# A change to a kernel

A Trainium2 kernel in raw Bass. Each change is traced through the code before it is run; then its result is given, and at the end why.

## The inputs

From the reference program:

~~~python
D_MODEL = 1024
BATCH = 1
SEQ = 512
DEPTH = 2
CHUNK = 64
Q_BLOCK = 128
N_MIXERS = 2
FOX_HEADS = 16
FOX_HEAD_DIM = D_MODEL // FOX_HEADS
HGRN_EXPAND = 128
HGRN_HEADS = D_MODEL // HGRN_EXPAND
HGRN_HEAD_DIM = HGRN_EXPAND
D_FF = -(-8 * D_MODEL // (3 * 256)) * 256
N_FOX = (DEPTH + 1) // 2
N_HGRN = DEPTH // 2
EPS = 1e-6
NORM_EPS = 1e-6
SB_HEADS = 8
SB_HEAD_DIM = 64
SB_WIDTH = SB_HEADS * SB_HEAD_DIM
POOL_WINDOWS = (2, 4, 8, 16)
POOL_GROUPS = len(POOL_WINDOWS)
POOL_WIDTH = D_MODEL - SB_WIDTH
POOL_GROUP_DIM = POOL_WIDTH // POOL_GROUPS
EVEN_IN_WIDTH = 3 * SB_WIDTH + POOL_WIDTH
EVEN_MIX_WIDTH = SB_WIDTH + POOL_WIDTH
GLA_HEADS = 4
GLA_KEY_WIDTH = D_MODEL // 2
GLA_VALUE_WIDTH = D_MODEL
GLA_KEY_DIM = GLA_KEY_WIDTH // GLA_HEADS
GLA_VALUE_DIM = GLA_VALUE_WIDTH // GLA_HEADS
GLA_GATE_RANK = 16
GLA_TAU = 16.0
ODD_IN_WIDTH = 2 * GLA_KEY_WIDTH + 2 * GLA_VALUE_WIDTH + GLA_GATE_RANK
FFN_HIDDEN = 2816
CONV_WIDTH = 3
N_EVEN = (DEPTH + 1) // 2
def setup_inputs(seed=0):
    out = dict(first_inputs(seed))
    for name, value in second_inputs(seed + 1).items():
        if name != "x":
            out[name + "_2"] = value
    return out
def setup_inputs(seed=0):
    import zlib
    import numpy as np
    out = dict(_drawn_inputs(seed))
    spreads = {}
    factors = {'hgrn_gnorm': 4.157,
     'mix_norm_even_2': 6.95,
     'sb_q_gain_2': 8.0,
     'sb_k_gain_2': 8.0,
     'mix_norm_odd_2': 5.328,
     'gla_b_a_2': 32.794,
     'gla_o_gain_2': 24.482,
     'ffn_norm_2': 5.411,
     'ffn_conv_b_2': 8.0}
    for name, (base, spread) in spreads.items():
        noise = np.random.default_rng([zlib.crc32(name.encode()), seed]).standard_normal(out[name].shape)
        drawn = base * np.exp(spread * noise) if base else spread * noise
        out[name] = __import__('jax').numpy.asarray(drawn.astype(out[name].dtype))
    for name, factor in factors.items():
        out[name] = (out[name] * factor).astype(out[name].dtype)
    return out
~~~

## The kernel

This version passes the check below. Parts that the changes do not touch are left out, as marked.

~~~python
from contextlib import ExitStack, contextmanager
import concourse.bass as bass
import numpy as np
from concourse import mybir
F32 = mybir.dt.float32
F32R = mybir.dt.float32r
U32 = mybir.dt.uint32
ACT = mybir.ActivationFunctionType
ALU = mybir.AluOpType
AX_X = mybir.AxisListType.X
P = 128
T = 512
TT = T // P
# ... lines 14 to 16 left out
FT = FF // P
# ... lines 18 to 27 left out
SB_DIM = 64
# ... lines 29 to 37 left out
        self.name, self.first, self.count, self.size = name, first, count, size
def plan_phases():
    ph, at = {}, 0
    for name, count, size in (
        ("fox_v", 8, IN_UNIT), ("fox_qk", 16, IN_UNIT), ("fox_out", 8, IN_UNIT),
        ("up0", 2 * FT, IN_UNIT), ("down0", 2 * DT, DOWN_UNIT),
        ("hgrn_v", 8, IN_UNIT), ("hgrn_g", 8, IN_UNIT), ("hgrn_qf", 16, IN_UNIT), ("hgrn_out", 8, IN_UNIT),
        ("up1", 2 * FT, IN_UNIT), ("down1", 2 * DT, DOWN_UNIT),
        ("sb_v", 4, IN_UNIT), ("sb_qk", 4, IN_UNIT), ("sb_mix", 8, IN_UNIT), ("sb_out", 8, IN_UNIT),
# ... lines 47 to 78 left out
def build(nc, io, stop=8):
    phases, n_units = plan_phases()
    order = list(phases)
    last_phase = OUT_PHASE[stop - 1]
    order = order[:order.index(last_phase) + 1]
    n_units = phases[last_phase].first + phases[last_phase].count
    following = {a: phases[b] for a, b in zip(order, order[1:])}
    with ExitStack() as ctx:
        sems = {}
        SHARED = {
# ... lines 89 to 95 left out
        def sem(name):
            name = SHARED.get(name, (name,))[0]
            if name not in sems:
                sems[name] = ctx.enter_context(nc.semaphore(name))
            return sems[name]
        CREDITED = ()
        def wait(eng, name, value):
            if isinstance(value, int) and value < 1:
                return
            of, base = SHARED.get(name, (name, 0))
            eng.wait_ge(sem(name), value + base + (of in CREDITED))
        LINE = 512
        place = [(nc.sbuf_base + LINE - 1) // LINE * LINE]
        def fixed(name, shape, dt=F32, at=None):
            size = 4 * int(np.prod(shape[1:]))
            offset = place[0] if at is None else at
# ... lines 112 to 124 left out
        ident = fixed("ident", [P, P])
# ... lines 126 to 136 left out
        class Region:
            def __init__(self, tag):
                self.tag, self.at = tag, arena
            def take(self, name, shape, dt=F32, at=None):
                size = 4 * int(np.prod(shape[1:]))
                offset = self.at if at is None else at
                if at is None:
                    self.at += (size + 31) // 32 * 32
                    assert self.at <= arena_end, (self.tag, name, self.at - arena_end)
                t = nc.alloc_sbuf_tensor_at(f"{self.tag}_{name}", shape, dt, offset=offset)
                return t
        ps = [ctx.enter_context(nc.psum_tensor(f"bank{i}", [P, T], F32)) for i in range(8)]
# ... lines 149 to 338 left out
        def act_rstd(act, q, bank, cols_of=slice(0, T), before=0):
# ... lines 340 to 344 left out
        def dve_rstd_columns(s):
            for tt in range(TT):
                sl = slice(tt * P, (tt + 1) * P)
# ... lines 348 to 374 left out
        def act_enter(act, s, values=None, middle=None):
# ... lines 376 to 428 left out
                nc.scalar.activation(out, out, ACT.Copy, scale=rstd_col[:, tt:tt + 1]).then_inc(sem("tokens_out"), 1)
# ... lines 430 to 448 left out
        def dve_enter(dve, s, middle=None, second=None):
# ... lines 450 to 541 left out
        def last_act(act, s, u):
# ... lines 543 to 546 left out
            def copied(n, done):
                nc.scalar.activation(y[:, i, HALVES[n]], ps[LAST_BANKS[s][n]][:, HALVES[n]], ACT.Copy,
                                     scale=cols[:, g:g + 1]).then_inc(sem(done), 1)
# ... lines 550 to 684 left out
        def act_ffn(act, s):
            f = s // 2
            act_enter(act, s)
            def up_body(j, u, last):
                for p in range(2):
# ... lines 690 to 697 left out
                    else:
                        m = FT * (f - 2) + ft
                        cb = COL[f"conv{f - 2}"]
                        for half, buf in enumerate((silu[:, p, :], conv_g[:])):
# ... lines 702 to 704 left out
                            nc.scalar.activation(buf, ps[up_bank(j, 2 * p + half)][:], ACT.Identity,
                                                 bias=cols[:, bass.ds(cb + 6 * FT + idx, 1)],
                                                 scale=cols[:, bass.ds(cb + 4 * FT + idx, 1)]).then_inc(sem("tap_ready"), 1)
# ... lines 708 to 713 left out
                    nc.scalar.activation(a_hi[:, ft, :], gated[:, p, :], ACT.Copy).then_inc(sem("ahi_ready"), 1)
# ... lines 715 to 723 left out
        def dve_ffn(dve, s):
# ... lines 725 to 727 left out
            def low_part(ft, p):
                dve.wait_ge(sem("ahi_ready"), FT * f + ft + 1)
                nc.vector.tensor_tensor(a_lo[:, ft, :], gated[:, p, :], a_hi[:, ft, :].bitcast(F32),
                                        ALU.subtract).then_inc(sem("a_ready"), 1)
            def up_body(j, u, last):
                for p in range(2):
# ... lines 734 to 736 left out
                    def scale(half):
# ... lines 738 to 743 left out
                    def taps(half, buf):
# ... lines 745 to 748 left out
                        nc.vector.scalar_tensor_tensor(buf[:, 1:T], bank[:, 0:T - 1],
                                                       cols[:, bass.ds(cb + 2 * FT + idx, 1)], buf[:, 1:T],
                                                       ALU.mult, ALU.add).then_inc(sem("tap1_ready"), 1)
                        dve.wait_ge(sem("tap1_ready"), 2 * m + half + 1)
                        nc.vector.scalar_tensor_tensor(buf[:, 2:T], bank[:, 0:T - 2],
                                                       cols[:, bass.ds(cb + idx, 1)], buf[:, 2:T],
                                                       ALU.mult, ALU.add).then_inc(sem("conv_ready"), 1)
# ... lines 756 to 869 left out
        F.at = at_pt
# ... lines 871 to 884 left out
        ROWS = [slice(0, 64), slice(64, P)]
# ... lines 886 to 913 left out
        def values_pe(v, pt, bank=7):
# ... lines 915 to 924 left out
        def pe_fox(pe):
# ... lines 926 to 932 left out
            pe.wait_ge(sem("tokens_out"), 4)
# ... lines 934 to 938 left out
            pe.wait_ge(sem("tokens_out"), 8)
# ... lines 940 to 997 left out
        def act_fox(act):
            def gate_split():
                act.wait_ge(sem("cols_loaded"), 32)
                act.wait_ge(sem("gate_loaded"), 16)
                nc.scalar.activation(sixteens(gate_hi), gate_eight(), ACT.Copy).then_inc(sem("fx_gate_hi"), 1)
# ... lines 1003 to 1006 left out
            nc.scalar.activation(g_abs[:], ps[3][:], ACT.Abs, bias=b).then_inc(sem("fx_ls"), 1)
            act.wait_ge(sem("fx_ls"), 1)
            nc.scalar.activation(g_exp[:], g_abs[:], ACT.Exp, scale=-1.0).then_inc(sem("fx_ls"), 1)
            act.wait_ge(sem("fx_ls"), 2)
            nc.scalar.activation(g_abs[:], g_exp[:], ACT.Ln, bias=1.0).then_inc(sem("fx_ls"), 1)
# ... lines 1012 to 1017 left out
            def query(m):
                used(act, u0 + 2 * m)
                nc.scalar.activation(q_hi[:], ps[0][:], ACT.Copy, scale=0.125).then_inc(sem("fx_qh"), 1)
            def key(m):
                used(act, u0 + 2 * m + 1)
                nc.scalar.activation(k_hi[:], ps[1][:], ACT.Copy).then_inc(sem("fx_kh"), 1)
# ... lines 1024 to 1028 left out
            def turned(m, hd):
                wait(act, "fx_turned", 2 * m + hd + 1)
                for bank, at, n, to in FOX_PT_PARTS[hd]:
                    nc.scalar.activation(fpt[hd][:, to:to + n], ps[bank][:, at:at + n], ACT.Copy).then_inc(sem("fx_pt"), 1)
            def output(m):
                wait(act, "fx_pv", m + 1)
                nc.scalar.activation(mix_hi[:, m, :], ps[7][:], ACT.Copy).then_inc(sem("fx_outh"), 1)
# ... lines 1036 to 1053 left out
        def dve_fox(dve):
# ... lines 1055 to 1061 left out
            def gate_split():
                dve.wait_ge(sem("cols_loaded"), 32)
                dve.wait_ge(sem("fx_gate_hi"), 1)
                nc.vector.tensor_tensor(sixteens(gate_lo), gate_eight(), sixteens(gate_hi).bitcast(F32),
                                        ALU.subtract).then_inc(sem("fx_gate"), 2)
# ... lines 1067 to 1075 left out
                odd = ident[:].rearrange("p (g o c) -> p g o c", o=2, c=16)[:, :, 1, :]
                nc.vector.tensor_reduce(c_sel[:], odd, AX_X, ALU.add).then_inc(sem("fx_zero"), 1)
                dve.wait_ge(sem("fx_zero"), 3)
                nc.vector.tensor_reduce(c_one[:, 2:3], c_sel[:], AX_X, ALU.add).then_inc(sem("fx_zero"), 1)
                dve.wait_ge(sem("fx_zero"), 4)
                nc.vector.tensor_scalar(c_one[:, 3:4], c_one[:, 2:3], -2.0, 1.0, ALU.mult, ALU.add).then_inc(sem("fx_zero"), 1)
# ... lines 1082 to 1085 left out
            nc.vector.tensor_scalar(c_sum[:], ps[3][:], b, 0.0, ALU.add, ALU.min).then_inc(sem("fx_setup"), 1)
            dve.wait_ge(sem("fx_setup"), 1)
            dve.wait_ge(sem("fx_ls"), 3)
            nc.vector.tensor_tensor(log_f[:], c_sum[:], g_abs[:], ALU.subtract).then_inc(sem("fx_setup"), 1)
            dve.wait_ge(sem("fx_setup"), 2)
            nc.vector.tensor_tensor_scan(c_sum[:], fox_ones[:], log_f[:], 0.0, ALU.mult, ALU.add).then_inc(sem("fx_setup"), 1)
# ... lines 1092 to 1097 left out
            nc.vector.scalar_tensor_tensor(c_part[:], c_hi[:].bitcast(F32), c_one[:, 3:4], c_part[:], ALU.mult,
                                           ALU.add).then_inc(sem("fx_setup"), 1)
            dve.wait_ge(sem("fx_setup"), 6)
            nc.vector.tensor_scalar(c_query[:], c_part[:], c_one[:, 0:1], c_one[:, 1:2], ALU.mult,
                                    ALU.add).then_inc(sem("fx_setup"), 1)
            def forget(m):
                nc.vector.tensor_scalar(c_key[:], c_part[:], c_head[:, 0, m:m + 1], c_head[:, 1, m:m + 1], ALU.mult,
                                        ALU.add).then_inc(sem("fx_c"), 1)
# ... lines 1106 to 1110 left out
            def query(m):
                wait(dve, "fx_qh", m + 1)
                nc.vector.scalar_tensor_tensor(q_lo[:], ps[0][:], 0.125, q_hi[:].bitcast(F32), ALU.mult, ALU.subtract)
            def key(m):
                wait(dve, "fx_kh", m + 1)
                nc.vector.tensor_tensor(k_lo[:], ps[1][:], k_hi[:].bitcast(F32), ALU.subtract).then_inc(sem("fx_qk"), 1)
            def masked(m, i):
# ... lines 1118 to 1120 left out
                nc.vector.tensor_tensor(z, z, f_mask[:], ALU.add).then_inc(sem("fx_masked"), 1)
# ... lines 1122 to 1130 left out
            def normalise(m, hd):
# ... lines 1132 to 1134 left out
                for qt in range(TT):
                    sl = cols_of(qt)
                    ins = nc.vector.tensor_scalar(fprob[hd][:, sl], fprob[hd][:, sl], rsums[:, hd, qt:qt + 1], None, ALU.mult)
                ins.then_inc(sem("fx_prob"), 1)
            def output(m):
                wait(dve, "fx_outh", m + 1)
                nc.vector.tensor_tensor(mix_lo[:, m, :], ps[7][:], mix_hi[:, m, :].bitcast(F32),
                                        ALU.subtract).then_inc(sem("fx_out"), 1)
# ... lines 1143 to 1164 left out
        def pool_fox(pool):
            for a in range(0, P, 16):
                rows, of = slice(a, a + 16), slice(a // 32 * 32, a // 32 * 32 + 16)
                for to, at, n in ((0, COL["fox_b"], 1), (1, COL["onehot"], FOX_HEADS)):
                    pool.dma_start(c_cols[rows, to:to + n], io["cols"][of, at:at + n], allow_slow_non_contiguous=True).then_inc(sem("fx_rows"), 16)
# ... lines 1170 to 1188 left out
        def stage(pool, v, vs, m, tag, used_name, used_per):
# ... lines 1190 to 1192 left out
            nc.gpsimd.tensor_tensor(vs[1][:], v[:, m, :, :], vs[0][:].bitcast(F32),
                                    ALU.subtract).then_inc(sem(tag + "_vs"), 1)
        def stage_values(pool, v, vs, n, tag, n_out, used_name, used_per):
            pool.wait_ge(sem("tokens_out"), n_out)
# ... lines 1197 to 1199 left out
            nc.scalar.preload_act_table_set("natural_log_exp_and_others")
        def sigmoid_table():
            nc.scalar.preload_act_table_set("sigmoid_and_others")
        B = [sq[:, 0, :], sq[:, 1, :], sq_sum[:], ln_ms[:], rstd[:]]
# ... lines 1204 to 1232 stand in the diff
            for tt in range(TT):
                ins = nc.tensor.transpose(ps[bank][:, tt * P:(tt + 1) * P], src[:, tt * P:(tt + 1) * P], ident[:])
            return ins
        def pe_hgrn(pe):
            pe_token_group(pe, 2, "hgrn_v", 0, 0, False)
            pe_token_group(pe, 2, "hgrn_v", 1, 4, True)
            pe.wait_ge(sem("tokens_out"), 12)
# ... lines 1240 to 1245 stand in the diff
                if l == 0:
# ... lines 1247 to 1270 stand in the diff
                for tt in range(TT - 1):
                    ins = nc.tensor.matmul(ps[5][:, tt * P:(tt + 1) * P], kd[:, tt, :], hv[:, b, tt, :], start=True, stop=True)
                ins.then_inc(sem("hg_ds"), 1)
            def output(b):
                wait(pe, "hg_acc", 4 * b + 4)
# ... lines 1276 to 1278 left out
                sc, qe = scs[b % 2], qes[b % 2]
                for tt in range(TT):
                    sl = slice(tt * P, (tt + 1) * P)
                    ins = nc.tensor.matmul(ps[7][:, sl], hv[:, b, tt, :], sc[:, sl], start=True, stop=not tt)
                    if tt:
                        ins = nc.tensor.matmul(ps[7][:, sl], st[:, tt - 1, :], qe[:, sl], start=False, stop=True)
# ... lines 1285 to 1342 left out
            wait(pe, "hg_take0", 8)
# ... lines 1344 to 1347 left out
            wait(pe, "hg_acc", 4 * 7 + 3)
            part(3, [0, 1])
            norm(7)
            part(2, [5])
            part(3, [2, 3, 4, 5])
            for c in range(4):
# ... lines 1354 to 1360 stand in the diff
            u0, u_out = u_of("hgrn_qf"), u_of("hgrn_out")
            def ex(out, src, name, scale=1.0):
                return nc.scalar.activation(out, src, ACT.Exp, scale=scale).then_inc(sem(name), 1)
            def cp(out, src, name):
                return nc.scalar.activation(out, src, ACT.Copy).then_inc(sem(name), 1)
            def cp_neg(out, src, name):
                return nc.scalar.activation(out, src, ACT.Copy, scale=-1.0).then_inc(sem(name), 1)
            for p in range(HEADS + 3):
                m, b, o = p - 1, p - 2, p - 3
                proj, lev, out, norm = p < HEADS, 0 <= m < HEADS, 0 <= b < HEADS, 0 <= o < HEADS
# ... lines 1371 to 1389 stand in the diff
                    wait(act, "hg_on", o)
                    nc.scalar.activation(hr, ps[4][:], ACT.Ln, bias=EPS, scale=1.0 / P).then_inc(sem("hg_rstd"), 1)
                def factor():
                    if norm:
# ... lines 1394 to 1396 left out
                        ex(hr, hr, "hg_rstd", -0.5)
                def keys():
                    if out:
                        wait(act, "hg_kdt", b + 1)
                        wait(act, "hg_ds", b)
                        cp(kd[:], tiles(ps[4][:]), "hg_kdh")
                def queries():
                    if lev:
                        wait(act, "hg_o", m - 1)
                        ex(qes[m % 2][:], hb[:], "hg_eb")
                        wait(act, "hg_st", 3 * (m - 1))
                        ex(decs[m % 2][:], tiles(hb[:])[:, :, P - 1], "hg_dec")
                def mixed():
                    if norm:
                        wait(act, "hg_og", o + 1)
                        cp(mix_hi[:, o, :], ho, "hg_outh")
# ... lines 1413 to 1418 left out
                    if proj:
                        ahead(convert_act, act, "hgrn_qf", 2 * (p % 2) + 1, u0 + 2 * p + 1, p >= HEADS - 2)
                    elif p == HEADS:
                        ahead(convert_act, act, "hgrn_out", 1, u_out + 1, False)
# ... lines 1423 to 1429 stand in the diff
                    if lev:
                        wait(act, "hg_kdt", m)
# ... lines 1432 to 1438 stand in the diff
                    level(1)
                    queries()
                    first_unit()
                    if o == 0:
# ... lines 1443 to 1447 left out
                    cp(hq[p % 2][:], ps[0][:], "hg_q")
# ... lines 1449 to 1455 left out
                    wait(act, "hg_k", p)
                    ex(sg1, sg0, "hg_sig", -1.0)
                    wait(act, "hg_sig", 3 * p + 1)
                    nc.scalar.activation(sg0, sg1, ACT.Ln, bias=1.0).then_inc(sem("hg_sig"), 1)
                    wait(act, "hg_sig", 3 * p + 2)
                    ex(sg1, sg0, "hg_sig", -1.0)
                    wait(act, "hg_sig", 3 * p + 3)
                    nc.scalar.activation(sg0, sg1, ACT.Ln, bias=lbt[:, 6, p:p + 1], scale=lbt[:, 7, p:p + 1]).then_inc(sem("hg_lf"), 1)
# ... lines 1464 to 1472 left out
                    first_unit()
                    near()
                    decayed()
                    second_unit()
# ... lines 1477 to 1484 stand in the diff
                        wait(act, "hg_out", b)
                        nc.scalar.activation(ho, ps[7][:], ACT.Square).then_inc(sem("hg_sq"), 1)
                if proj:
                    taken()
# ... lines 1489 to 1493 left out
        def dve_hgrn(dve):
            lt = COL["lb_table"]
            row = lambda r: cols[:, lt + r * DT:lt + (r + 1) * DT]
# ... lines 1497 to 1502 left out
            link(nc.vector.tensor_tensor(lbt[:, 0, :], row(0), row(1), ALU.max))
            link(nc.vector.tensor_tensor(lbt[:, 0, :], lbt[:, 0, :], row(2), ALU.max))
            for r in range(3):
                ins = nc.vector.tensor_tensor(lbt[:, 1 + r, :], row(r), lbt[:, 0, :], ALU.subtract)
            ins.then_inc(sem("hg_lb"), 1)
            for t in scs:
                link(nc.vector.memset(t[:], 0.0))
            dve.wait_ge(sem("hg_lbe"), 1)
            link(nc.vector.tensor_tensor(lbt[:, 6, :], lbt[:, 1, :], lbt[:, 2, :], ALU.add))
            link(nc.vector.tensor_tensor(lbt[:, 4, :], lbt[:, 6, :], lbt[:, 3, :], ALU.add))
            link(nc.vector.reciprocal(lbt[:, 5, :], lbt[:, 4, :]))
            link(nc.vector.tensor_tensor(lbt[:, 6, :], lbt[:, 6, :], lbt[:, 5, :], ALU.mult))
# ... lines 1515 to 1521 stand in the diff
                return nc.vector.tensor_tensor(out, a, c, op).then_inc(sem(name), 1)
            def take(head, l):
# ... lines 1524 to 1547 stand in the diff
                    elif p == HEADS:
                        ahead(convert_dve, dve, "hgrn_out", 0, u_out, False)
                def second_unit():
                    if proj:
                        ahead(convert_dve, dve, "hgrn_qf", 2 * (p % 2) + 1, u0 + 2 * p + 1, p >= HEADS - 2)
                    elif p == HEADS:
                        ahead(convert_dve, dve, "hgrn_out", 1, u_out + 1, False)
                def far_takes():
                    if out:
                        wait(dve, "hg_lv", 5 * b + 4)
                        wait(dve, "hg_take0", b + 1)
# ... lines 1559 to 1564 left out
                def near():
                    if lev:
                        wait(dve, "hg_e", 7 * m + 6)
                        tt_(near_k[:], hk[m % 2][:], near_k[:], ALU.mult, "hg_pr")
                        tt_(near_q[:], hq[m % 2][:], near_q[:], ALU.mult, "hg_pr")
                def decayed():
                    if lev:
                        wait(dve, "hg_e", 7 * m + 7)
                        tt_(kd_flat[:], hk[m % 2][:], kd_flat[:], ALU.mult, "hg_kd")
                def queries():
                    if lev:
                        wait(dve, "hg_eb", m + 1)
                        tt_(qes[m % 2][:], hq[m % 2][:], qes[m % 2][:], ALU.mult, "hg_qe")
                def states():
                    if out:
# ... lines 1580 to 1583 left out
                        for c in (1, 2):
                            wait(dve, "hg_st", 3 * b + c)
                            nc.vector.scalar_tensor_tensor(st[:, c, :], st[:, c - 1, :], decs[b % 2][:, c:c + 1],
                                                           ps[5][:, c * P:(c + 1) * P], ALU.mult, ALU.add).then_inc(sem("hg_st"), 1)
# ... lines 1588 to 1592 left out
                def gate():
                    if norm:
                        wait(dve, "hg_on", o + 1)
                        tt_(ho, ho, hgate[:, o, :], ALU.mult, "hg_og")
                def mixed():
                    if norm:
                        wait(dve, "hg_outh", o + 1)
                        tt_(mix_lo[:, o, :], ho, mix_hi[:, o, :].bitcast(F32), ALU.subtract, "hg_out")
                far_takes()
                if lev:
                    wait(dve, "hg_q", m + 1)
                    wait(dve, "hg_k", m + 1)
                if proj:
# ... lines 1606 to 1624 left out
                    second_unit()
                    if lev:
                        wait(dve, "hg_lv", 5 * m + 2)
                        wait(dve, "hg_o", m - 1)
# ... lines 1629 to 1636 stand in the diff
                    nc.vector.tensor_tensor_scan(hb[:], scan_mask[:], sg0, 0.0, ALU.mult, ALU.add).then_inc(sem("hg_b"), 1)
                else:
                    near_take()
                    product(0)
# ... lines 1641 to 1652 left out
                    if lev:
                        wait(dve, "hg_lv", 5 * m + 2)
                        wait(dve, "hg_o", m - 1)
                        take(m, 1)
# ... lines 1657 to 1672 stand in the diff
                                        ALU.subtract).then_inc(sem("hg_d"), 1)
        sb, _, _ = mixer_region("sb")
        sv = nc.alloc_sbuf_tensor_at("sb_values", [P, 4, TT, P], F32, offset=sb.at); sb.at += 16 * T
        sqn = [sb.take(f"q{m}", [P, T]) for m in range(4)]
        skn = [sb.take(f"k{m}", [P, T]) for m in range(4)]
        s_fail = [sb.take(f"fail_{x}", [P, NB]) for x in "ab"]
        s_beta = [sb.take(f"beta_{x}", [P, NB]) for x in "ab"]
        s_mask = sb.take("mask", [P, 4, P], F32R)
# ... lines 1681 to 1684 left out
        pool_w = nc.alloc_sbuf_tensor_at("pool_w", [P, 4, P], F32, offset=sb.at); sb.at += 16 * P
        s_mask_raw = sb.take("mask_raw", [P, 4, P])
        assert sb.at <= arena_end, sb.at - arena_end
        px = nc.alloc_sbuf_tensor_at("pool_x", [P, 4, T], F32, offset=mix_at + 4 * (DT + 4) * T)
# ... lines 1689 to 1702 left out
        def pe_sb(pe):
# ... lines 1704 to 1708 left out
            pe.wait_ge(sem("tokens_out"), 16 + 1)
# ... lines 1710 to 1714 left out
            pe.wait_ge(sem("tokens_out"), 16 + 4)
# ... lines 1716 to 1727 left out
            def scores(m):
                wait(pe, "sb_qk", m + 1)
                def score(hd, qt):
                    r = ROWS[hd]
# ... lines 1732 to 1821 left out
        def act_sb(act):
# ... lines 1823 to 1825 left out
            def raw_out(n, unit, bank):
# ... lines 1827 to 1830 left out
                nc.scalar.activation(qk_of(n)[:], ps[bank][:], ACT.Copy).then_inc(sem("sb_raw"), 1)
            def norm_ln(n):
                wait(act, "sb_ms", n + 1)
                nc.scalar.activation(factors[n], ps[NORM_BANK[n]][:], ACT.Ln, bias=SB_DIM * EPS if n % 2 == 0 else EPS,
                                     scale=1.0 if n % 2 == 0 else 1.0 / SB_DIM).then_inc(sem("sb_ln"), 1)
            def norm_exp(n):
                wait(act, "sb_ln", n + 1)
                nc.scalar.activation(factors[n], factors[n], ACT.Exp, scale=-0.5).then_inc(sem("sb_rstd"), 1)
            def pool_input(g, unit, bank):
                used(act, unit)
                nc.scalar.activation(px[:, g, :], ps[bank][:], ACT.Copy).then_inc(sem("sb_px"), 1)
# ... lines 1842 to 1850 left out
            def turned(m, hd):
                wait(act, "sb_turned", 2 * m + hd + 1)
                for bank, at, n, to in PT_PARTS[hd]:
                    nc.scalar.activation(s_fail[hd][:, to:to + n], ps[bank][:, at:at + n], ACT.Copy).then_inc(sem("sb_pt"), 1)
            def output(m):
                wait(act, "sb_pv", m + 1)
                nc.scalar.activation(mix_hi[:, m, :], ps[SB_VALUES[m]][:], ACT.Copy).then_inc(sem("sb_outh"), 1)
            def pool_scaled(n):
# ... lines 1859 to 1862 left out
                nc.scalar.activation(B[2], ps[1][:], ACT.Copy, scale=cols[:, c:c + 1]).then_inc(sem("sb_pscaled"), 1)
                wait(act, "sb_pscaled", n + 1)
                nc.scalar.activation(mix_hi[:, 4 + g, :], B[2], ACT.Copy).then_inc(sem("sb_phi"), 1)
# ... lines 1866 to 1935 left out
        def dve_sb(dve):
# ... lines 1937 to 1948 left out
            def pool_window(n):
# ... lines 1950 to 1957 left out
                for r in range(g + 1):
# ... lines 1959 to 1961 left out
                    nc.vector.tensor_tensor(dst[:, sh:T], src[:, sh:T], src[:, 0:T - sh], ALU.add).then_inc(sem("sb_window"), 1)
# ... lines 1963 to 1968 left out
                nc.vector.tensor_tensor(px[:, g, 0:16], dst[:, 0:16], px[:, g, 0:16], ALU.subtract).then_inc(sem("sb_pooled"), 1)
            def pool_low(n):
                g = POOL_ORDER[n]
                wait(dve, "sb_phi", n + 1)
                nc.vector.tensor_tensor(mix_lo[:, 4 + g, :], B[2], mix_hi[:, 4 + g, :].bitcast(F32),
                                        ALU.subtract).then_inc(sem("sb_pool_out"), 1)
# ... lines 1975 to 1981 left out
            def remaining(m, heads=(0, 1)):
                for g, (hd, tiles, _) in enumerate(SB_GROUPS):
# ... lines 1984 to 1987 left out
                    for qt in tiles:
                        n = P * (qt + 1)
                        rev = s_fail[hd][:, cols_of(qt)][:, ::-1]
                        nc.vector.tensor_tensor_scan(rev, rev, s_zero[:, 0:n], 1.0, ALU.mult, ALU.add).then_inc(sem("sb_cum"), 1)
                    wait(dve, "sb_beta", 4 * m + g + 1)
                    for k_, qt in enumerate(tiles):
                        a, n = PROB_AT[qt], P * (qt + 1)
                        wait(dve, "sb_cum", 8 * m + done + k_ + 1)
# ... lines 1996 to 1998 left out
            def output(m):
                wait(dve, "sb_outh", m + 1)
                nc.vector.tensor_tensor(mix_lo[:, m, :], ps[SB_VALUES[m]][:], mix_hi[:, m, :].bitcast(F32),
                                        ALU.subtract).then_inc(sem("sb_out"), 1)
# ... lines 2003 to 2037 left out
        def pool_sb(pool):
            used(pool, u_of("sb_v") - 1)
            for part, (to, of) in enumerate(((ROWS, ROWS), (ROWS, ROWS[::-1]))):
                for i, name in enumerate(("ident", "negmask_strict")):
                    if part:
                        for a, b in zip(to, of):
                            nc.gpsimd.dma_start(s_mask_raw[a, 2 + i, :], io[name][b, :]).then_inc(sem("sb_consts"), 16)
                    else:
                        nc.gpsimd.dma_start(s_mask_raw[:, i, :], io[name]).then_inc(sem("sb_consts"), 16)
            for dst, name in ((s_block, "block_ones"), (p_inv, "pool_inv"), (pool_w, "pool_w")):
                nc.gpsimd.dma_start(dst[:], io[name]).then_inc(sem("sb_consts"), 16)
# ... lines 2049 to 2060 left out
        ga.at = at_st + 24 * 1024
# ... lines 2062 to 2075 left out
        def pe_gla(pe):
# ... lines 2077 to 2079 left out
            pe.wait_ge(sem("tokens_out"), 24)
# ... lines 2081 to 2085 left out
            pe.wait_ge(sem("tokens_out"), 28)
# ... lines 2087 to 2100 left out
            def turn(m):
                wait(pe, "gla_kd", m + 1)
                wait(pe, "gla_st", 8 * m)
                pe_turn_kd(pe, 6, B[1]).then_inc(sem("gla_kdt"), 1)
# ... lines 2105 to 2164 left out
        def act_gla(act):
            def gate_split():
                wait(act, "gla_consts", GLA_CONSTS)
                nc.scalar.activation(gate_pairs(g_hi), gate_pairs(g_raw)[:, :, 0:1, :].to_broadcast([P, IN_UNIT // 32, 2, 16]),
                                     ACT.Copy).then_inc(sem("gla_gate_hi"), 1)
            act_enter(act, 6, lambda b, tt: gv[:, 2 * b:2 * b + 2, tt, :], gate_split)
            wait(act, "gla_low", 1)
            nc.scalar.activation(a_low[:], ps[7][:], ACT.Copy).then_inc(sem("gla_alow"), 1)
# ... lines 2173 to 2183 left out
            for p in range(GLA_HEADS + 2):
# ... lines 2185 to 2210 left out
                if mix:
# ... lines 2212 to 2221 left out
                    for t in range(TT):
                        nc.scalar.activation(g_on[:, t, :], ps[g_tokens[t // 2]][:, (t % 2) * 256:(t % 2 + 1) * 256], ACT.Copy,
                                             scale=g_rs[:, t:t + 1]).then_inc(sem("gla_scaled"), 1)
# ... lines 2225 to 2492 left out
def program(nc, arrays, stop=8):
    io = {n: nc.dram_tensor(f"in_{n}", a.shape, mybir.dt.from_np(a.dtype), kind="ExternalInput").ap()
          for n, a in arrays.items()}
    io["out"] = nc.dram_tensor("out_h", (DT, P, T), F32, kind="ExternalOutput").ap()
# ... lines 2497 to 2505 left out
~~~

## The check

Each version is built for the chip and then run in the instruction-level simulator with its race detector on. The run must end, and the outputs must be finite and agree with the reference within bounds. A version can fail by a data race, a semaphore race, a deadlock, NaN or inf, wrong values, a read of memory that it has not written, or a refusal by the build. The simulator fills memory that was never written with NaN and refuses most reads of bytes that still belong to an earlier tile.

## Change 1, to the kernel above

~~~diff
--- before.py
+++ after.py
@@ -1204,29 +1204,47 @@
         hg, hg_v, hg_g = mixer_region("hgrn")
         hv = hg_v[:].rearrange("p (m t c) -> p m t c", m=8, t=TT)
         hgate = hg_g[:].rearrange("p (m t) -> p m t", m=8)
+        hv_odd = nc.alloc_sbuf_tensor_at("hgrn_v_odd", [P, 2, 8, P], F32, offset=hg.at)
+        hv_rows = nc.dram_tensor("hgrn_v_rows", (2, P, 8, P), F32, kind="Internal").ap()
         HEADS = 8
         HGRN_OUT = (0, 1, 2, 3) * 2
         LEVELS = 4
         hq = [hg.take(f"q_{x}", [P, T]) for x in "ab"]
-        hk = [hg.take(f"k_{x}", [P, T]) for x in "ab"]
+        hk = [hg.take(f"k_{x}", [P, 2, 2, P]) for x in "ab"]
         hb = hg.take("b", [P, T])
-        lv = [hg.take(f"lv{l}", [P, T]) for l in range(LEVELS)]
+        lv_k = [hg.take(f"lv_k{l}", [P, T // 2]) for l in range(LEVELS)]
+        lv_q = [hg.take(f"lv_q{l}", [P, T // 2]) for l in range(LEVELS)]
         near_q = hg.take("near_q", [P, T])
-        near_k = hg.take("near_k", [P, T])
-        kd_flat = hg.take("kd_flat", [P, T])
+        near_k = hg.take("near_k", [P, 2, 2, P])
+        kd_flat = hg.take("kd_flat", [P, 2, 2, P])
         scs = [hg.take(f"scores_{x}", [P, T]) for x in "ab"]
         qes = [hg.take(f"qe_{x}", [P, T]) for x in "ab"]
         kd = hg.take("kd", [P, TT, P])
         st = hg.take("st", [P, TT - 1, P])
-        lv_mask = hg.take("lv_mask", [P, 4, P], U32)
+        lv_mask = [hg.take(f"lv_mask{l}", [P, T // 2], U32) for l in range(1, LEVELS)]
+        near_mask = hg.take("near_mask", [P, 2, P], U32)
         scan_mask = hg.take("scan_mask", [P, T])
         neg_mid = hg.take("neg_mid", [P, TT])
         decs = [hg.take(f"dec_{x}", [P, TT]) for x in "ab"]
         lbt = hg.take("lbt", [P, 9, DT])
+        hg_masks_at = hg.at
         ho, hr = (hg.take(n, [P, T])[:] for n in ("ho", "hr"))
         sg0, sg1 = B[0], B[1]
+        raw_masks = [nc.alloc_sbuf_tensor_at(f"hgrn_raw_mask{x}", [P, 4, P], U32, offset=hg_masks_at + 2048 * x) for x in range(2)]
         def halves(t, l):
             return t.rearrange("p (g x y) -> p g x y", x=2, y=64 >> l)
+        def packed(t, l):
+            return t.rearrange("p (g y) -> p g y", y=64 >> l)
+        def by_role(t, l):
+            return t.rearrange("p (u g x y) -> p u g x y", u=2, x=2, y=64 >> l)
+        def parity(t, odd):
+            return t.rearrange("p (u o c) -> p u o c", u=2, o=2)[:, :, odd, :]
+        def in_order(t, odd):
+            return t[:, :, ::-1] if odd else t
+        def keys_of(t, l):
+            y_ = 64 >> l
+            a = t[:]
+            return bass.AP(a.tensor, a.offset, [list(a.ap[0]), [2 * y_, P // y_], [2 * P + y_, 2], [1, y_]])
         def tiles(t):
             return t.rearrange("p (t c) -> p t c", t=TT)
         def pe_turn_kd(pe, bank, src):
@@ -1240,6 +1258,7 @@
             pe_gates(pe, 2, "hgrn_g", 0)
             pe.wait_ge(sem("tokens_out"), 16)
             pe.wait_ge(sem("gates_out"), 6)
+            wait(pe, "hg_turned", 32)
             u0 = u_of("hgrn_qf")
             def level(m, l):
                 wait(pe, "hg_pr", 6 * m + l + 1)
@@ -1247,24 +1266,25 @@
                     wait(pe, "hg_take0", m)
                 if l == 2:
                     wait(pe, "hg_acc", 4 * (m - 1) + 3)
-                for tt in range(TT):
-                    t = lv[l][:, tt * P:(tt + 1) * P]
-                    at = 256 * (l % 2) + 64 * tt
-                    out = ps[2 + l // 2][:, at:at + 64].rearrange("p (g y) -> p g y", y=64 >> l)
-                    ins = nc.tensor.matmul(out, t, halves(t, l)[:, :, 1, :], start=True, stop=True)
+                for u in range(2):
+                    sl = slice(u * P, (u + 1) * P)
+                    at = 256 * (l % 2) + P * u
+                    ins = nc.tensor.matmul(ps[2 + l // 2][:, at:at + P], lv_k[l][:, sl], lv_q[l][:, sl], start=True, stop=True)
                 ins.then_inc(sem("hg_lv"), 1)
             def near(m):
                 wait(pe, "hg_pr", 6 * m + 6)
                 wait(pe, "hg_acc", 4 * m)
                 for tt in range(TT):
                     sl = slice(tt * P, (tt + 1) * P)
-                    ins = nc.tensor.matmul(ps[6][:, sl], near_k[:, sl], near_q[:, sl], start=True, stop=True)
+                    ins = nc.tensor.matmul(ps[6][:, sl], near_k[:, tt % 2, tt // 2, :], near_q[:, sl], start=True, stop=True)
                 ins.then_inc(sem("hg_lv"), 1)
             def turn(m, norms):
                 wait(pe, "hg_kd", m + 1)
                 wait(pe, "hg_kdh", m)
                 wait(pe, "hg_rstd", 2 * norms - 1)
-                pe_turn_kd(pe, 4, kd_flat).then_inc(sem("hg_kdt"), 1)
+                for tt in range(TT):
+                    ins = nc.tensor.transpose(ps[4][:, tt * P:(tt + 1) * P], kd_flat[:, tt % 2, tt // 2, :], ident[:])
+                ins.then_inc(sem("hg_kdt"), 1)
             def state(b):
                 wait(pe, "hg_kdh", b + 1)
                 wait(pe, "hg_st", 3 * b)
@@ -1354,7 +1374,7 @@
                 part(c, [6])
             pe_out(pe, 2, "hgrn_out", out_ready, HGRN_OUT)
         def act_hgrn(act):
-            act_enter(act, 2, lambda b, tt: hv[:, 4 * b:4 * b + 4, tt, :])
+            act_enter(act, 2, lambda b, tt: hv_odd[:, tt // 2, 4 * b:4 * b + 4, :] if tt % 2 else hv[:, 4 * b:4 * b + 4, tt, :])
             act.wait_ge(sem("hg_lb"), 1)
             nc.scalar.activation(lbt[:, 1:4, :], lbt[:, 1:4, :], ACT.Exp).then_inc(sem("hg_lbe"), 1)
             act_gates(act, "hgrn_g", hgate)
@@ -1371,19 +1391,21 @@
                 def level(l):
                     if lev and l:
                         wait(act, "hg_d", 4 * m + l)
-                        ex(lv[l][:], lv[l][:], "hg_e")
+                        nc.scalar.activation(lv_k[l][:], lv_k[l][:], ACT.Exp)
+                        ex(lv_q[l][:], lv_q[l][:], "hg_e")
                     elif lev:
                         wait(act, "hg_b", m + 1)
                         cp_neg(neg_mid[:], tiles(hb[:])[:, :, 63], "hg_neg")
                         wait(act, "hg_lv", 5 * (m - 1) + 1)
                         for tt in range(TT):
                             mid = tt * P + 63
-                            nc.scalar.activation(lv[0][:, tt * P:mid + 1], hb[:, tt * P:mid + 1], ACT.Exp,
+                            to = lv_k[0][:, P * (tt // 2) + 64 * (tt % 2):P * (tt // 2) + 64 * (tt % 2) + 64]
+                            nc.scalar.activation(to[:, ::-1] if tt % 2 else to, hb[:, tt * P:mid + 1], ACT.Exp,
                                                  bias=hb[:, mid:mid + 1], scale=-1.0)
                         wait(act, "hg_neg", m + 1)
                         for tt in range(TT):
                             sl = slice(tt * P + 64, (tt + 1) * P)
-                            ins = nc.scalar.activation(lv[0][:, sl], hb[:, sl], ACT.Exp, bias=neg_mid[:, tt:tt + 1])
+                            ins = nc.scalar.activation(lv_q[0][:, 64 * tt:64 * tt + 64], hb[:, sl], ACT.Exp, bias=neg_mid[:, tt:tt + 1])
                         ins.then_inc(sem("hg_e"), 1)
                 def factor_log():
                     wait(act, "hg_ms", o + 1)
@@ -1423,7 +1445,9 @@
                 def near():
                     if lev:
                         wait(act, "hg_d", 4 * m + 4)
-                        ex(near_k[:], near_q[:], "hg_e", -1.0)
+                        for odd in range(2):
+                            ins = nc.scalar.activation(in_order(near_k[:, odd], odd), parity(near_q[:], odd), ACT.Exp, scale=-1.0)
+                        ins.then_inc(sem("hg_e"), 1)
                         wait(act, "hg_e", 7 * m + 5)
                         ex(near_q[:], near_q[:], "hg_e")
                 def decayed():
@@ -1432,7 +1456,9 @@
                         for tt in range(TT):
                             sl = slice(tt * P, (tt + 1) * P)
                             last = (tt + 1) * P - 1
-                            ins = nc.scalar.activation(kd_flat[:, sl], hb[:, sl], ACT.Exp, bias=hb[:, last:last + 1], scale=-1.0)
+                            to = kd_flat[:, tt % 2, tt // 2, :]
+                            ins = nc.scalar.activation(to[:, ::-1] if tt % 2 else to, hb[:, sl], ACT.Exp, bias=hb[:, last:last + 1],
+                                                       scale=-1.0)
                         ins.then_inc(sem("hg_e"), 1)
                 if p < HEADS:
                     level(0)
@@ -1477,8 +1503,11 @@
                 def taken():
                     if lev:
                         wait(act, "hg_acc", 4 * m + 1)
-                        cp(halves(scs[m % 2][:], 0)[0:64, :, 1, :], ps[2][0:64, 0:256].rearrange("p (g y) -> p g y", y=64),
-                           "hg_take0")
+                        for odd in range(2):
+                            r = ROWS[odd]
+                            ins = nc.scalar.activation(parity(scs[m % 2][:], odd)[r, :, 64:P],
+                                                       ps[2][r, 0:256].rearrange("p (u o y) -> p u o y", u=2, o=2)[:, :, odd, :], ACT.Copy)
+                        ins.then_inc(sem("hg_take0"), 1)
                 def squared():
                     if out:
                         wait(act, "hg_o", b + 1)
@@ -1515,7 +1544,8 @@
             link(nc.vector.tensor_scalar(lbt[:, 7, :], lbt[:, 6, :], -1.0, 1.0, ALU.mult, ALU.add))
             link(nc.vector.tensor_scalar(lbt[:, 8, :], lbt[:, 7, :], -1.0, None, ALU.mult))
             dve_ahead_only(dve, "hgrn_g")
-            dve.wait_ge(sem("hg_consts"), 32)
+            dve.wait_ge(sem("hg_consts"), 48)
+            wait(dve, "hg_masks", 8)
             link(nc.vector.memset(tiles(scan_mask[:])[:, :, 64:65], 1.0))
             u0, u_out = u_of("hgrn_qf"), u_of("hgrn_out")
             def tt_(out, a, c, op, name):
@@ -1524,24 +1554,23 @@
                 sc = scs[head % 2][:]
                 wait(dve, "hg_acc", 4 * head + l - 1)
                 if l == 4:
-                    nc.vector.copy_predicated(tiles(sc), lv_mask[:, 3:4, :].to_broadcast([P, TT, P]),
-                                              tiles(ps[6][:])).then_inc(sem("hg_acc"), 1)
+                    four = lambda t: t.rearrange("p (u o c) -> p u (o c)", u=2, o=2)
+                    mask = near_mask[:].rearrange("p (n o) c -> p n (o c)", n=1).to_broadcast([P, 2, 2 * P])
+                    nc.vector.copy_predicated(four(sc), mask, four(ps[6][:])).then_inc(sem("hg_acc"), 1)
                     return
                 bank = ps[2 + l // 2][:, 256 * (l % 2):256 * (l % 2) + 256]
-                y_ = 64 >> l
-                out = sc.rearrange("p (t g x y) -> p t g x y", t=TT, x=2, y=y_)[:, :, :, 1, :]
-                mask = lv_mask[:, l - 1:l, :].rearrange("p o (g x y) -> p o g x y", x=2, y=y_)[:, :, :, 1, :]
-                nc.vector.copy_predicated(out, mask.to_broadcast([P, TT, 64 // y_, y_]),
-                                          bank.rearrange("p (t g y) -> p t g y", t=TT, y=y_)).then_inc(sem("hg_acc"), 1)
+                nc.vector.copy_predicated(halves(sc, l)[:, :, 1, :], packed(lv_mask[l - 1][:], l),
+                                          packed(bank, l)).then_inc(sem("hg_acc"), 1)
             for p in range(HEADS + 3):
                 m, b, o = p - 1, p - 2, p - 3
                 proj, lev, out, norm = p < HEADS, 0 <= m < HEADS, 0 <= b < HEADS, 0 <= o < HEADS
                 def product(l):
                     if lev:
                         wait(dve, "hg_e", 7 * m + l + 1)
-                        t = halves(lv[l][:], l)
-                        nc.vector.tensor_tensor(t[:, :, 1, :], halves(hq[m % 2][:], l)[:, :, 1, :], t[:, :, 1, :], ALU.mult)
-                        tt_(t[:, :, 0, :], halves(hk[m % 2][:], l)[:, :, 0, :], t[:, :, 0, :], ALU.mult, "hg_pr")
+                        q = packed(lv_q[l][:], l)
+                        nc.vector.tensor_tensor(q, halves(hq[m % 2][:], l)[:, :, 1, :], q, ALU.mult)
+                        k = lv_k[l][:].rearrange("p (g x y) -> p g x y", x=2, y=64 >> l)
+                        tt_(k, keys_of(hk[m % 2], l), k, ALU.mult, "hg_pr")
                 def first_unit():
                     if proj:
                         ahead(convert_dve, dve, "hgrn_qf", 2 * (p % 2), u0 + 2 * p, p >= HEADS - 2)
@@ -1629,8 +1658,10 @@
                         take(m, 1)
                     wait(dve, "hg_sig", 3 * p + 3)
                     wait(dve, "hg_kd", p - 1)
-                    nc.vector.tensor_scalar(hk[p % 2][:], sg1, lbt[:, 8, p:p + 1], lbt[:, 7, p:p + 1],
-                                            ALU.mult, ALU.add).then_inc(sem("hg_k"), 1)
+                    for odd in range(2):
+                        ins = nc.vector.tensor_scalar(in_order(hk[p % 2][:, odd], odd), parity(sg1, odd), lbt[:, 8, p:p + 1],
+                                                      lbt[:, 7, p:p + 1], ALU.mult, ALU.add)
+                    ins.then_inc(sem("hg_k"), 1)
                     wait(dve, "hg_lf", p + 1)
                     wait(dve, "hg_e", 7 * p)
                     wait(dve, "hg_d", 4 * p)
@@ -1657,16 +1688,39 @@
             dve_out(dve, 2, "hgrn_out", HGRN_OUT)
         def pool_hgrn(pool):
             used(pool, u_of("hgrn_v") - 1)
-            nc.gpsimd.dma_start(lv_mask[:], io["lv_mask"]).then_inc(sem("hg_consts"), 16)
+            nc.gpsimd.dma_start(raw_masks[0][:], io["lv_mask"]).then_inc(sem("hg_consts"), 16)
+            nc.gpsimd.dma_start(raw_masks[1][:], io["lv_mask"][::-1]).then_inc(sem("hg_consts"), 16)
             nc.gpsimd.dma_start(scan_mask[:], io["scan_mask"]).then_inc(sem("hg_consts"), 16)
+            wait(pool, "hg_consts", 48)
+            pool.wait_ge(sem("tokens_out"), 16)
+            for u in range(2):
+                nc.gpsimd.dma_start(hv_rows[u], hv_odd[:, u]).then_inc(sem("hg_odd"), 16)
+            wait(pool, "hg_odd", 32)
+            for u in range(2):
+                nc.gpsimd.dma_start(hv[:, :, 2 * u + 1, :], hv_rows[u, ::-1]).then_inc(sem("hg_turned"), 16)
+            for odd, raw_mask in enumerate(raw_masks):
+                for l in range(1, LEVELS):
+                    of = halves(raw_mask[:, l - 1, :], l)[:, :, 1, :]
+                    for u in range(2):
+                        at = P * u + 64 * odd
+                        ins = nc.gpsimd.tensor_copy(packed(lv_mask[l - 1][:, at:at + 64], l), of)
+                    ins.then_inc(sem("hg_masks"), 1)
+                nc.gpsimd.tensor_copy(near_mask[:, odd, :], raw_mask[:, 3, :]).then_inc(sem("hg_masks"), 1)
             for m in range(HEADS):
                 wait(pool, "hg_b", m + 1)
                 for l in range(1, LEVELS):
                     wait(pool, "hg_lv", 5 * (m - 1) + l + 1)
-                    b_, d_, half = halves(hb[:], l), halves(lv[l][:], l), 64 >> l
+                    b_, half = halves(hb[:], l), 64 >> l
                     middle = b_[:, :, 0, half - 1:half].to_broadcast([P, T // (2 * half), half])
-                    nc.gpsimd.tensor_tensor(d_[:, :, 1, :], b_[:, :, 1, :], middle, ALU.subtract)
-                    nc.gpsimd.tensor_tensor(d_[:, :, 0, :], middle, b_[:, :, 0, :], ALU.subtract).then_inc(sem("hg_d"), 1)
+                    nc.gpsimd.tensor_tensor(packed(lv_q[l][:], l), b_[:, :, 1, :], middle, ALU.subtract)
+                    for u in range(2):
+                        slots = halves(lv_k[l][:, P * u:P * (u + 1)], l)
+                        for odd in range(2):
+                            of = halves(hb[:, P * (2 * u + odd):P * (2 * u + odd + 1)], l)
+                            mid = of[:, :, 0, half - 1:half].to_broadcast([P, 64 // half, half])
+                            to = slots[:, :, odd, :]
+                            ins = nc.gpsimd.tensor_tensor(to[:, ::-1, ::-1] if odd else to, mid, of[:, :, 0, :], ALU.subtract)
+                    ins.then_inc(sem("hg_d"), 1)
                 wait(pool, "hg_lv", 5 * m)
                 v = lambda t: t.rearrange("p (g x) -> p g x", x=8)
                 nc.gpsimd.tensor_tensor(v(near_q[:]), v(hb[:]), v(hb[:])[:, :, 3:4].to_broadcast([P, T // 8, 8]),
~~~

### Trace

1. Hunks in order.
 - Region: adds `hv_odd` at the current `hg.at` and a DRAM scratch `hv_rows`; gives `hk`, `near_k`, `kd_flat` the shape [P,2,2,P]; splits `lv` into `lv_k`/`lv_q` [P,256]; splits the mask into three [P,256] masks and `near_mask`; lays `raw_masks` over `ho`/`hr`.
 - PE: a wait on `hg_turned` 32; `level` becomes two matmuls; `near` and `turn` index the new shapes.
 - ACT: odd value tiles go to `hv_odd`; level, near, decayed and `taken` use reversed odd tiles.
 - DVE: waits `hg_consts` 48 and `hg_masks` 8; `take`, `product` and the `hk` write change.
 - Pool: three mask DMAs, the DRAM turn of `hv_odd`, mask copies, new level subtractions.

2. Does `hv_odd` alias live data? It is 2*8*128*4 = 8192 bytes at `hg.at`, and the next four takes (`q_a`, `q_b`, `k_a`, `k_b`) are 2048 each, so it covers exactly those. ACT writes it in `act_enter`; Pool reads it by DMA after `pool.wait_ge(sem("tokens_out"), 16)`. The first `hq` write is `cp(hq[p % 2][:], ps[0][:], "hg_q")`, fed by a `hgrn_qf` projection. PE issues that only after `wait(pe, "hg_turned", 32)`, and Pool issued those DMAs only after `wait(pool, "hg_odd", 32)`. `hk` is written after `hg_sig` 3p+3, itself downstream of a projection. The alias is ordered.

3. DMA counts. `hg_consts`: three DMAs of 16, both waiters ask 48. `hg_odd`: two, wait 32. `hg_turned`: two, wait 32. The Trainium skill's DMA page warns that an intermediate value of a shared semaphore says nothing about which bytes landed; every wait here is for the total, so it holds. The DRAM read of `hv_rows` comes after the write's full count, as that page requires.

4. Shapes of the turn. `hv_odd[:, u]` is [128,8,128], as is `hv_rows[u]`. The return goes from `hv_rows[u, ::-1]` to `hv[:, :, 2 * u + 1, :]`, again [128,8,128]. Row r of an odd tile then holds token 127-r. The negative step is on a DRAM dimension with contiguous rows inside; partitions of the SBUF side stay in dim 0. The Trainium skill does not say anything against a negative DRAM step. `act_enter` hands out `hv_odd[:, tt // 2, 4 * b:4 * b + 4, :]`, [128,4,128], the shape of the even case.

5. Are keys placed right? Level 0, tt=1: target columns 64..127, reversed, so key j lands at 127-j. For tt=2: columns 128..191 forward. For tt=3: 192..255 reversed. Level 1, half=32: odd key g*64+j should land at 127-64g-j = (1-g)*64+32+(31-j), that is g reversed, x=1, y reversed; `slots[:, :, odd, :]` with `to[:, ::-1, ::-1]` gives this. Level 3 has half=8 and 8 groups, and the same identity holds. Even keys occupy x=0, so all 256 columns are written.

6. Does `keys_of` match? `hk` is [odd][u][c], written by `in_order(hk[p % 2][:, odd], odd)`, reversed for odd. The pattern is g step 2y count 128/y, x step 256+y, y step 1. For l=1: g=0..3 covers u=0 then u=1 of the even half, and x=1 adds 256+32, the odd half at its x=1 slot. The largest index is 192+288+31 = 511, inside 512. It matches the (g x y) view of `lv_k`. Three free dimensions on a vector `tensor_tensor`; the scalar-operands page calls its layout three 3-D patterns, so this fits if the partition is separate. The old `copy_predicated` operand "p t g y" also had three.

7. Level matmul. `lv_k[l][:, sl]` gives M=128; `lv_q[l][:, sl]` gives N=128, tile 2u then 2u+1. Output columns run 256*(l%2)+128*u, up to 512: one bank. Even rows and odd rows mix in one product; the unwanted quarter (odd keys against even queries) must be dropped. `taken` copies rows 0:64 for even and 64:128 for odd via `ROWS[odd]`, from [64,2,64] to [64,2,64]. For l=1..3 the mask must drop it. Even tiles use the raw mask, true only at x=0 rows of the query's own block; odd tiles use the row-reversed mask, true at x=1 rows. That drops it, provided the raw mask is the block mask the old `take` already used.

8. Mask build. For l=1, `of` is [128,2,32]; `packed(lv_mask[0][:, at:at + 64], 1)` is [128,2,32]; `at` runs 0,128 for even and 64,192 for odd, so column block 64t belongs to tile t, as in `lv_q` and `bank`. `take` uses out [128,8,32], mask [128,8,32], bank [128,8,32]. Near: `four(sc)` [128,2,256], mask broadcast [128,2,256]. `hg_masks` gets 3+1 per parity, 8 in all. It is ordered before the first `take`, because DVE waits 8 before its loop.

9. Do `raw_masks` outlive their bytes? They cover `ho` and `hr`, 2048 each. `ho` is first written by `squared` at p=2 and `hr` at p=3 in the printed lines. Both follow PE work on products DVE made after `hg_masks` 8. Their arrival is guarded by the same `used(pool, u_of("hgrn_v") - 1)` that guarded `lv_mask`.

10. Counts per head. `hg_e`: 1 for level 0, 3 for levels, 2 for near, 1 for decayed = 7. `hg_pr`: 4+2 = 6. `hg_lv`: 4+1 = 5. `hg_acc` remains 4. `hg_d`: 3 levels plus near = 4. `level` drops the increment on the `lv_k` Exp, but the `lv_q` Exp follows it on ACT, whose queue the PSUM page calls strict FIFO. Pool's last subtraction carries `hg_d`; each Q7 core takes its instructions in order and the completion joins all eight, so earlier ones are covered.

11. Reuse for m=1. Pool rewrites `lv_k[1]` after `hg_lv` 5*0+2 = 2, level 1 of head 0 read by PE; ACT rewrites `lv_k[0]` after 1. Level 0's bank half is reused after `hg_take0` m. `take(m,1)` and `taken` overlap in score columns 96:128, but `taken` waits `hg_acc` 4m+1. Nothing here is loose.

12. State path. `kd_flat[:, tt % 2, tt // 2, :]` is written reversed for odd tiles, multiplied by `hk` in the same layout, and transposed tile by tile into ps[4]; its key rows match the reversed `hv` tile. `near_k` agrees likewise. Sums over keys are then permutation-invariant.

13. Could the new waits lock? DVE waits on Pool's masks; Pool waits on `tokens_out` 16 from `act_enter`, which precedes ACT's `hg_lb` wait. DVE's entry and its `hgrn_g` ahead work come before its wait. PE does `hgrn_v` and `hgrn_g` before `hg_turned`. No cycle shows.

14. Space: the masks grow from 2048 to 4096 bytes; the rest is equal. The arena total cannot be formed from the printed lines, nor the semaphore count after three new names. Those are the residual risks.

15. Weighing: the riskiest access is `hv_odd` lying under `hq`/`hk`; `wait(pe, "hg_turned", 32)` closes it. Layout, masks and counts agree, so the forecast is a pass, with a small chance of a build refusal over space or access patterns.

Verdict before the run: it passes the check (chance of passing: 80 in 100).

### Result

The version was refused by the build.

~~~text
ValueError: I-16863: neuron-cc cannot compile the DMA traced at kernel.py:1692. Its source access pattern on in_lv_mask is [[-512, 128], [1, 512]] ([step, count] in elements, after Bass reshaped it to match the other side), starting at element 65024. Dim 0 has a step of -512, and only a later dim may step backwards through DRAM. Issue one DMA for each step of dim 0, or copy in forward order and reorder afterwards (a matmul with a flipped identity reverses the partitions of finite values).
  line 2558, in kernel: r = run_bass_kernel_spmd(nc, [{f"in_{n}": a for n, a in arrays.items()}], core_ids=[0])
~~~

## Trying a fix

The build refuses the second mask load: `raw_masks[1][:]` from `io["lv_mask"][::-1]` reads rows of 512 elements backwards, starting at 127*512 = 65024. The SBUF side holds partitions in dim 0, so the reversed rows are the source's dim 0 with step -512, and only a later dim may step backwards. Step 4 of the trace accepted the same slip in `hv_rows[u, ::-1]`, whose dim 0 would step -1024; its refusal would come next. A repair must put the reversal behind another dim. A copy from DRAM to DRAM can: `u` leads for the values, the mask level for the masks. Both then load forwards. Staging the mask from `raw_masks[0]` keeps every shape printed; 384 single-row DMAs would also satisfy the message, at far more instructions.

~~~diff
--- before.py
+++ after.py
@@ -1207,4 +1207,7 @@
         hv_odd = nc.alloc_sbuf_tensor_at("hgrn_v_odd", [P, 2, 8, P], F32, offset=hg.at)
         hv_rows = nc.dram_tensor("hgrn_v_rows", (2, P, 8, P), F32, kind="Internal").ap()
+        hv_flip = nc.dram_tensor("hgrn_v_flip", (2, P, 8, P), F32, kind="Internal").ap()
+        mask_rows = nc.dram_tensor("hgrn_mask_rows", (4, P, P), U32, kind="Internal").ap()
+        mask_flip = nc.dram_tensor("hgrn_mask_flip", (4, P, P), U32, kind="Internal").ap()
         HEADS = 8
         HGRN_OUT = (0, 1, 2, 3) * 2
@@ -1690,13 +1693,18 @@
             used(pool, u_of("hgrn_v") - 1)
             nc.gpsimd.dma_start(raw_masks[0][:], io["lv_mask"]).then_inc(sem("hg_consts"), 16)
-            nc.gpsimd.dma_start(raw_masks[1][:], io["lv_mask"][::-1]).then_inc(sem("hg_consts"), 16)
             nc.gpsimd.dma_start(scan_mask[:], io["scan_mask"]).then_inc(sem("hg_consts"), 16)
-            wait(pool, "hg_consts", 48)
+            wait(pool, "hg_consts", 32)
+            nc.gpsimd.dma_start(mask_rows.rearrange("l p c -> p l c"), raw_masks[0][:]).then_inc(sem("hg_odd"), 16)
             pool.wait_ge(sem("tokens_out"), 16)
             for u in range(2):
                 nc.gpsimd.dma_start(hv_rows[u], hv_odd[:, u]).then_inc(sem("hg_odd"), 16)
-            wait(pool, "hg_odd", 32)
+            wait(pool, "hg_odd", 48)
+            nc.gpsimd.dma_start(mask_flip, mask_rows[:, ::-1]).then_inc(sem("hg_odd"), 16)
+            nc.gpsimd.dma_start(hv_flip, hv_rows[:, ::-1]).then_inc(sem("hg_odd"), 16)
+            wait(pool, "hg_odd", 80)
+            nc.gpsimd.dma_start(raw_masks[1][:], mask_flip.rearrange("l p c -> p l c")).then_inc(sem("hg_consts"), 16)
             for u in range(2):
-                nc.gpsimd.dma_start(hv[:, :, 2 * u + 1, :], hv_rows[u, ::-1]).then_inc(sem("hg_turned"), 16)
+                nc.gpsimd.dma_start(hv[:, :, 2 * u + 1, :], hv_flip[u]).then_inc(sem("hg_turned"), 16)
+            wait(pool, "hg_consts", 48)
             for odd, raw_mask in enumerate(raw_masks):
                 for l in range(1, LEVELS):
~~~

Dim 0 of the two flips steps forwards by 16384 and 131072; the backward steps of -128 and -1024 sit in dim 1 and cannot merge with dim 0. `hg_odd` counts three DMAs to 48 and two more to 80; `hg_consts` still ends at 48, `hg_turned` at 32. Each later batch follows a wait for the earlier full count, and no semaphore is added. The remaining risk is a second fault that the refusal hid, in space or access patterns; a pass is likelier. Chance of passing: 75 in 100.

The patched version passed the check.

The run confirms that the patched version builds and stays within the check's bounds; it was not run on a chip. The patch cures the fault, and the pass covers both flips together, neither alone. That `hv_rows[u, ::-1]` would have been refused next is likely, not shown. Putting the reversal behind another dim was one choice and not a must: the message also offers one DMA for each step of dim 0, or a forward copy that is reordered afterwards. Given up is an early mirrored mask: its flip now waits for `hg_odd` 48, value copies included, though `mask_rows` needs only its own copy.

## Why change 1 failed

The rule that decides the case comes from the build's message: a DMA's DRAM-side access pattern may step backwards in a later dim, not in dim 0. Before the change nothing here was reversed: `lv_mask` was loaded forwards in one DMA, and `act_enter` wrote the odd value tiles straight into `hv`, with no DMA behind it.

On a chip. The build refuses this version, so no program exists and nothing reaches a chip.

The trace in hindsight. Step 4 went wrong. It met `hv_rows[u, ::-1]`, noted that the reversal lies on the DRAM side, and accepted it because it had found no objection to a negative DRAM step. Its remark that partitions stay in dim 0 was applied to the SBUF side alone. It never wrote out the source as [step, count] pairs, which would have shown which dim descends.

Step 3 passed over the line that was refused: it counted the three `hg_consts` increments without looking at the reversed source of the second one.

Step 14 named the arena space and the semaphore count as residual risks. Step 15 left room for a refusal over access patterns, but named no line, and ranked the `hv_odd` alias as the riskiest access instead. The count checks in steps 3 and 10 recount correctly; they do not bear on the refusal. Step 7 has a slip that does not bear on it either: the part of each level product that pairs keys and queries of different parity is half of it, not a quarter, because even keys against odd queries must be dropped as well as odd keys against even queries.

To carry over. When a change reverses a DRAM tensor inside a DMA, write the DRAM side as [step, count] pairs and see which dim carries the negative step: by this build's message, dim 0 may not step backwards.
